# A change to a kernel

A Trainium2 kernel in raw Bass. Each change is traced through the code before it is run; then its result is given, and at the end why.

## The inputs

From the reference program:

~~~python
D_MODEL = 1024
BATCH = 1
SEQ = 512
DEPTH = 1
CHUNK = 64
N_META = 16
Q_BLOCK = 128
HEAD_DIM = 64
ROPE_DIM = HEAD_DIM // 4
ROPE_THETA = 500000.0
SB_HEADS = 8
DSA_HEADS = 8
KV_LATENT = 128
NOPE_DIM = HEAD_DIM - ROPE_DIM
IDX_HEADS = 8
IDX_DIM = 64
TOPK_MAX = 256
N_GROUPS = 4
EXP_PER_GROUP = 8
N_EXPERTS = N_GROUPS * EXP_PER_GROUP
TOP_E = 2
D_EXPERT = 512
EXPERT_BLOCK = 128
NORM_EPS = 1e-6
SB_W = SB_HEADS * HEAD_DIM
DSA_W = DSA_HEADS * HEAD_DIM
SPLITS = (SB_W, SB_W, SB_W, DSA_W, KV_LATENT, ROPE_DIM, IDX_HEADS * IDX_DIM, IDX_DIM, IDX_HEADS, D_MODEL, D_MODEL)
IN_WIDTH = 3 * SB_W + DSA_W + KV_LATENT + ROPE_DIM + IDX_HEADS * IDX_DIM + IDX_DIM + IDX_HEADS + 2 * D_MODEL
D_MIX = D_MODEL
CONV_CH = D_MIX // 2
CONV_GROUPS = 8
CONV_K = 3
N_HEADS = 8
N_KV_HEADS = 2
ATTN_WIDTH = N_HEADS * HEAD_DIM
KV_WIDTH = N_KV_HEADS * HEAD_DIM
IN_WIDTH_2 = 3 * CONV_CH + ATTN_WIDTH + 2 * KV_WIDTH
WINDOW = 128
BLOCK = 128
N_BUCKETS = 32
MAX_DISTANCE = 128
def setup_inputs(seed=0):
    out = dict(first_inputs(seed))
    for name, value in second_inputs(seed + 1).items():
        if name != "x":
            out[name + "_2"] = value
    return out
def setup_inputs(seed=0):
    import zlib
    import numpy as np
    out = dict(_drawn_inputs(seed))
    spreads = {}
    factors = {'b_group': 2.943,
     'b_router': 2.982,
     'q_norm_g_2': 4.786,
     'k_norm_g_2': 4.656,
     'sinks_2': 200.0}
    for name, (base, spread) in spreads.items():
        noise = np.random.default_rng([zlib.crc32(name.encode()), seed]).standard_normal(out[name].shape)
        drawn = base * np.exp(spread * noise) if base else spread * noise
        out[name] = jnp.asarray(drawn.astype(out[name].dtype))
    for name, factor in factors.items():
        out[name] = (out[name] * factor).astype(out[name].dtype)
    return out
~~~

## The kernel

This version passes the check below. Parts that the changes do not touch are left out, as marked.

~~~python
import numpy as np
import concourse.bass as bass
from concourse import mybir
from concourse.alu_op_type import AluOpType as ALU
from contextlib import ExitStack
from functools import partial
F32 = mybir.dt.float32
F32R = mybir.dt.float32r
U32 = mybir.dt.uint32
I32 = mybir.dt.int32
F16 = mybir.dt.float16
ACT = mybir.ActivationFunctionType
AX = mybir.AxisListType.X
# ... lines 14 to 20 left out
        self.sem, self.by, self.n, self.at, self.total = sem, by, 0, {}, None
# ... lines 22 to 40 left out
    def then_inc(self, sem, value):
        return self
# ... lines 43 to 47 left out
    def wait_ge(self, sem, value):
        if value > self.seen.get(id(sem), 0):
            self.seen[id(sem)] = value
            if not self.counting:
                self.eng.wait_ge(sem, value)
# ... lines 53 to 93 left out
O_WORK = 47360
# ... lines 95 to 107 left out
        self.ac = counter(name + "_act") if "ac" in has else None
        self.dv = counter(name + "_dve") if "dv" in has else None
        self.po = counter(name + "_pool") if "po" in has else None
# ... lines 111 to 120 left out
def build(nc, A, ctx):
    with nc.sbuf_tensor("arena", [128, ARENA], F32) as AR:
        pass
    PS = ctx.enter_context(nc.psum_tensor("psum", [128, 8, 512], F32))
# ... lines 125 to 131 left out
    def alias(off, words):
        if (off, words) not in names:
            with ExitStack() as before:
                if off:
                    before.enter_context(nc.sbuf_tensor(f"before_{off}_{words}", [128, off], F32))
# ... lines 137 to 141 left out
    def at(off, n):
        return AR[:, off:off + n]
    def at3(off, a, b):
        return AR[:, off:off + a * b].rearrange("p (a b) -> p a b", a=a)
    def short(off, n):
        return AR[:, off:off + n // 2].bitcast(F16)
# ... lines 148 to 152 left out
    CST = at(O_CST, C_N)
# ... lines 154 to 161 left out
    IO = CST[:, C_IOTA:C_IOTA + 128]
# ... lines 163 to 168 left out
    OW = O_WORK
# ... lines 170 to 340 left out
    def split_upper(ac, i):
        raw, there = proj_raw(i)
# ... lines 343 to 346 left out
    def split_lower(dv, i):
        raw, there = proj_raw(i)
# ... lines 349 to 483 left out
    def proj_dv(dv):
        step[0] = 0
# ... lines 486 to 490 left out
        def pair(x):
# ... lines 492 to 584 left out
    S = Stage(counter, "stick", "pe ac dv po")
# ... lines 586 to 693 left out
        ac.activation(e, e, ACT.Exp, scale=-1.0).then_inc(*S.ac())
        ac.wait_ge(*S.ac.now())
        ac.activation(e, e, ACT.Ln, bias=1.0).then_inc(*S.ac(*name))
# ... lines 697 to 720 left out
    step = [0]
    def sums(dv, count):
        for _ in range(count):
# ... lines 724 to 766 left out
        po.affine_select(out=x, in_=x, pattern=[[1, 128]], compare_op=ALU.is_gt, fill=0.0,
                         base=0, channel_multiplier=-1).then_inc(*S.po(*name))
# ... lines 769 to 807 left out
    def sparse_pe(pe):
# ... lines 809 to 826 left out
        def index(n):
            nk, np_, w = keys_of(n)
            for j in range(4):
                for i in range(np_):
                    for x in range(2):
                        p0, b = 64 * x, 2 * x + i
                        claim(b)
                        ins = pe.matmul(PS[:, b, 0:w], QI[p0:p0 + 64, j, 128 * n:128 * n + 128],
                                        (KID if x else KIX)[p0:p0 + 64, i * w:i * w + w], True, True)
                        if i == np_ - 1:
                            ins.then_inc(*D.pe("index", n, 2 * j + x))
                        bank[b] = D.ac["index", n, 2 * j + x]
# ... lines 839 to 889 left out
    def sparse_ac(ac):
# ... lines 891 to 898 left out
        def index(n):
            nk, np_, w = keys_of(n)
            for h in range(8):
                b = 2 * (h % 2)
                if n or h > 1:
                    ac.wait_ge(*(D.dv["score", n, h - 2] if h > 1 else D.dv["score", n - 1, h + 6]))
                ac.wait_ge(*D.pe["index", n, h])
                ac.activation(RS[h % 2][:, 0:nk].rearrange("p (a b) -> p a b", a=np_), PS[:, b:b + np_, 0:w], ACT.Relu).then_inc(
                    *D.ac("index", n, h))
# ... lines 908 to 912 left out
        before = None
        for n in range(4):
            nk, _, _ = keys_of(n)
# ... lines 916 to 945 left out
    def sparse_dv(dv):
        def view(n, x):
            nk, np_, _ = keys_of(n)
# ... lines 949 to 961 left out
        def best(n):
            nk, _, _ = keys_of(n)
# ... lines 964 to 979 left out
        for _ in best(0):
            pass
        before = None
# ... lines 983 to 1049 left out
    def split_up(ac, i):
        raw, there, kk = up_raw(i)
# ... lines 1052 to 1055 left out
    def split_rest(dv, i):
        raw, there, kk = up_raw(i)
# ... lines 1058 to 1326 left out
        def own():
            dv.wait_ge(*R.dv.now())
# ... lines 1329 to 1453 left out
        po.indirect_dma_start(out=XR[g % 2], out_offset=None, in_=xu,
                              in_offset=bass.IndirectOffsetOnAxis(ap=XI[:, g:g + 1].bitcast(U32), axis=0),
                              bounds_check=T - 1, oob_is_err=False).then_inc(*d_x[g % 2]("x", g))
    def store_y(po, s, x, inc):
        po.indirect_dma_start(out=yb, out_offset=bass.IndirectOffsetOnAxis(ap=YI[:, s:s + 1].bitcast(U32), axis=0),
                              in_=YS[x], in_offset=None, bounds_check=4 * T + 127, oob_is_err=False).then_inc(*inc)
# ... lines 1460 to 1472 left out
    def place(i, kk):
# ... lines 1474 to 1735 left out
    def combine_ac(ac):
        def first(n):
# ... lines 1738 to 1758 left out
    X = XT[:, :, META:TK]
# ... lines 1760 to 1813 left out
        def own():
            dv.wait_ge(*FN.dv.now())
# ... lines 1816 to 1843 left out
        def own():
            dv.wait_ge(*FN.dv.now())
# ... lines 1846 to 1891 left out
    def splits_ac(ac):
        made = [0]
        def ahead(j):
            while made[0] < min(j, 26):
                i = made[0]
                made[0] += 1
                raw, there = mix_raw(i)
# ... lines 1899 to 1903 left out
    def splits_dv(dv):
        made = [0]
        def ahead(j):
            while made[0] < min(j, 26):
                i = made[0]
                made[0] += 1
                raw, there = mix_raw(i)
# ... lines 1911 to 1920 left out
    def mix_pe(pe):
        final_pe(pe)
        before = [None] * 8
# ... lines 1924 to 1926 left out
        def product(j, b, ks, rows, there):
# ... lines 1928 to 1977 left out
        def turned(n):
            kc0, _ = width(n)
# ... lines 1980 to 1990 left out
        def values(n):
            kc0, _ = width(n)
# ... lines 1993 to 2041 left out
        def there(k):
# ... lines 2043 to 2049 left out
        before[3] = F.dv["score", 3]
# ... lines 2051 to 2058 left out
        before[0], before[1], before[2], before[6] = F.dv["mean", 3], F.dv["normed", 3], F.dv["normed", 3], F.ac["y square", 3]
# ... lines 2060 to 2077 left out
    def mix_ac(ac):
# ... lines 2079 to 2094 left out
        def exponentials(n):
            kc0, _ = width(n)
# ... lines 2097 to 2102 left out
        def turned(n):
            kc0, _ = width(n)
# ... lines 2105 to 2172 left out
    def mix_dv(dv):
        ahead = splits_dv(dv)
        def own():
            dv.wait_ge(*F.dv.now())
# ... lines 2177 to 2195 left out
        def score(n):
# ... lines 2197 to 2206 left out
            dv.tensor_reduce(ST[:, 0:8], sc, AX, ALU.max, negate=True).then_inc(*F.dv())
# ... lines 2208 to 2211 left out
        def turned(n):
            kc0, _ = width(n)
# ... lines 2214 to 2239 left out
        def split(r):
            for y in range(2):
                v = parts(YZ[y], 2)[:, :, :, 128 * r:128 * r + 128]
                dv.wait_ge(*F.ac["y split", r, y])
                dv.tensor_tensor(v[:, 1], YT2[:, 2 * y:2 * y + 2, 128 * r:128 * r + 128], v[:, 0].bitcast(F32),
                                 ALU.subtract).then_inc(*(F.dv("y split", r) if y else F.dv()))
        def conv_split(i):
            v = parts(HCR[i], 2)
            dv.wait_ge(*F.ac["conv split", i])
            dv.tensor_tensor(v[:, 1], YC[:, 2 * i:2 * i + 2, :], v[:, 0].bitcast(F32), ALU.subtract).then_inc(
# ... lines 2250 to 2301 left out
    N3, K = Stage(counter, "norm3", "pe ac dv"), Stage(counter, "keys", "pe ac dv")
    d_keys, d_xs, d_hl, d_hrest, d_xl = (dma_counter(x) for x in ("keys", "xs", "hl", "hrest", "xl"))
    H2 = at3(OW, 8, T)
    KEYS = at3(O_TEMP + 1536, 16, 128)
    xs = nc.dram_tensor("xs", [128, 8, 512], F32, kind="Internal").ap()
    hs = nc.dram_tensor("hs", [128, 8, 512], F32, kind="Internal").ap()
    DT, SMALL_T = 320, 64
# ... lines 2309 to 2314 stand in the diff
    OG = [O_TEMP, 0]
    assert o <= 2 * O_TEMP
# ... lines 2317 to 2332 stand in the diff
    SF3 = TI[:, 0:2].rearrange("p n h k -> p (n h k)").rearrange("p (h k) -> p h k", h=16)
    EQ3 = [x.rearrange("p (h k i) -> p h k i", h=4, k=16) for x in (at(O_IT, 1024), at(O_IT + 1536 + 1024 + 128 + 512, 1024))]
    NUM3 = PI[2].rearrange("p h k -> p (h k)")
# ... lines 2336 to 2345 left out
    NUM2 = at(OW + 4096, 128)
    NUMF = at(OW + 4352, 128)
    PX2 = at(OW + 4224, 128)
    EQS = [short(x, 2048).rearrange("p (s g a t) -> p s g a t", s=2, g=4, t=2) for x in (OW, OW + 2048, O_IT)]
# ... lines 2350 to 2360 stand in the diff
    FH = [alias(O_TEMP + 9216 + 1024 * k, 1024) for k in range(5)] + [alias(O_EQ + 1024 * k, 1024) for k in range(3)]
    WQH = [alias(O_TEMP, 1024), alias(O_EQ + 3072, 1024)]
    o = O_TEMP + 9216 + 5 * 1024
# ... lines 2364 to 2367 left out
    FP = [at(RING + 2048 + DT * i, DT) for i in range(6)] + [at(DT * i, DT) for i in range(2)]
    es = nc.dram_tensor("es", [128, 8 * DT], F32, kind="Internal").ap()
    FIRST_IN = ((0,), (1, 2), (3, 4), (5, 6), (7,))
    FIRST_SPLIT = {4: 0, 6: 1, 7: 2, 10: 3, 11: 4, 13: 5, 14: 6}
    d_fu = [dma_counter(f"first{i}") for i in range(5)]
# ... lines 2373 to 2382 left out
    def norm3_sums(pe, i):
        pe.wait_ge(*N3.ac["square", i])
        for n in range(4):
            first = i == 0 and n == 0
            ins = pe.matmul(PS[:, 3, 0:4] if first else PS[:, 3, n:n + 1], SQ8[i][:, 128 * n:128 * n + 128],
                            CST[:, C_SEL + 127:C_SEL + 131] if first else NEG[:, 0:1], first, i == 7 and n == 3)
# ... lines 2389 to 2392 left out
    def keys_sp(sp):
# ... lines 2394 to 2399 left out
        for x, those in enumerate(FIRST_IN):
            if x:
                sp.wait_ge(*K.pe["q", x - 1, 3])
# ... lines 2403 to 2405 left out
        wait_all(sp, K)
        sp.wait_ge(*d_xs["hs"])
        sp.wait_ge(*Y.ac["out", 5])
        sp.dma_start(out=es[:, 0:6 * DT], in_=at(RING + 2048, 6 * DT)).then_inc(*d_es())
        sp.wait_ge(*Y.ac["out", 7])
        sp.dma_start(out=es[:, 6 * DT:8 * DT], in_=at(0, 2 * DT)).then_inc(*d_es())
    def keys_pe(pe):
        def scores(c):
            i, f = c // 4, c % 4
            pe.wait_ge(*K.ac["q", i, f])
            if i:
                pe.wait_ge(*K.ac["s", c - 4])
            if c == 0:
                pe.wait_ge(*d_keys.end())
            for n in range(4):
                ins = pe.matmul(PS[:, 4 + f, 128 * n:128 * n + 128], QP[i % 2][:, f, 128 * n:128 * n + 128],
                                KEYS[:, c, :], True, True)
            ins.then_inc(*K.pe("s", c))
        pe.wait_ge(*N3.dv["scale"])
        over_rows(pe, 4, RR[:, 0:4]).then_inc(*N3.pe("scale"))
        for c in range(16):
            i, f = c // 4, c % 4
            if i:
                pe.wait_ge(*K.ac["q", i - 1, f])
            w = [x[:, :].rearrange("p (k b) -> p k b", k=8) for x in (WQH[c % 2], query_lower(c))]
            pe.wait_ge(*Y.ac["wq", c])
            for k in range(8):
                pe.wait_ge(*Y.ac["rows", k])
                pe.matmul(PS[:, f, :], w[0][:, k, :], query_rows(k)[:, 0, :], k == 0, False)
            pe.wait_ge(*Y.po["wq", c])
            for k in range(8):
                pe.matmul(PS[:, f, :], w[1][:, k, :], query_rows(k)[:, 0, :], False, False)
            for k in range(8):
                pe.wait_ge(*K.dv["rows", k])
                ins = pe.matmul(PS[:, f, :], w[0][:, k, :], query_rows(k)[:, 1, :], False, k == 7)
            ins.then_inc(*K.pe("q", i, f))
# ... lines 2442 to 2444 left out
        for u in range(8):
            pe.wait_ge(*Y.po["lower", u])
            if u > 2:
                pe.wait_ge(*Y.ac["out", u - 3])
            else:
                pe.wait_ge(*K.ac["q", 3, u])
            w = [x[u][:, :].rearrange("p (k b) -> p k b", k=8) for x in (FUH, FUL)]
            for k in range(8):
                hv = query_rows(k)[:, :, 0:DT]
                for i, (x, y) in enumerate(THREE):
                    ins = pe.matmul(PS[:, u % 3, 0:DT], w[x][:, k, :], hv[:, y, :], k == 0 and i == 0, k == 7 and i == 2)
            ins.then_inc(*Y.pe("product", u))
        wait_all(pe, K)
        pe.wait_ge(*d_xs["hs"])
    def out_first(ac, u):
        ac.wait_ge(*Y.pe["product", u])
        ac.activation(FP[u], PS[:, u % 3, 0:DT], ACT.Copy).then_inc(*Y.ac("out", u))
    def keys_ac(ac):
        def scores(c):
            if c > 1:
                ac.wait_ge(*K.dv["best", c - 2])
            ac.wait_ge(*K.pe["s", c])
            ac.activation(SS[c % 2], PS[:, 4 + c % 4, :].rearrange("p (a b) -> p a b", a=4), ACT.Copy).then_inc(*K.ac("s", c))
        def first_split(u):
            ac.wait_ge(*first_there(u))
            ac.activation(FUH[u][:, :], at(FU[u] + 1024, 1024), ACT.Copy).then_inc(*Y.ac("upper", u))
# ... lines 2471 to 2513 left out
    def keys_dv(dv):
        def own():
            dv.wait_ge(*K.dv.now())
# ... lines 2517 to 2520 left out
        def pairs(h):
            return [(CU[:, n, :], CV[:, n, :], TV[:, n, h, :], TI[:, n, h, :]) for n in range(4)]
        def top16(items, *name):
            own()
            for src, _, v, _ in items:
                dv.max(v[:, 0:8], src).then_inc(*K.dv())
            own()
            for src, _, v, x in items:
                dv.max_index(x[:, 0:8].bitcast(U32), v[:, 0:8], src).then_inc(*K.dv())
            for src, tmp, v, _ in items:
                dv.match_replace(tmp, v[:, 0:8], src, -3.0e38).then_inc(*K.dv())
            own()
            for _, tmp, v, _ in items:
                dv.max(v[:, 8:16], tmp).then_inc(*K.dv())
            own()
            for k, (_, tmp, v, x) in enumerate(items):
                dv.max_index(x[:, 8:16].bitcast(U32), v[:, 8:16], tmp).then_inc(
                    *(K.dv(*name) if k == len(items) - 1 else K.dv()))
# ... lines 2539 to 2546 left out
        for k in range(8):
            dv.wait_ge(*Y.ac["rows", k])
            dv.scalar_tensor_tensor(query_rows(k)[:, 1], H2[:, k, :], MOD[:, 24 + k:25 + k], query_rows(k)[:, 0].bitcast(F32),
                                    ALU.add, ALU.subtract).then_inc(*K.dv("rows", k))
        for c in range(16):
            dv.wait_ge(*K.ac["s", c])
# ... lines 2553 to 2555 left out
            if c > 2 and c % 2:
                dv.wait_ge(*Y.po["sums", c // 2 - 1])
                cands = pairs(c // 2 - 1)
            mine = [(SS[c % 2][:, n, :], TM[:, n, :], SV[:, n, c, :], SI[:, n, c, :]) for n in range(4)]
            top16(mine + cands, "best", c)
        top16(sums(7), "best", 16)
        own()
        dv.tensor_copy(SF, SI.bitcast(U32)).then_inc(*K.dv("index"))
        wait_all(dv, K)
    def keys_po(po):
        def query_rest(c):
            po.wait_ge(*Y.ac["wq", c])
            po.tensor_tensor(query_lower(c)[:, :], query_raw(c), WQH[c % 2][:, :].bitcast(F32), ALU.subtract).then_inc(
                *Y.po("wq", c))
        def first_rest(u):
            po.wait_ge(*Y.ac["upper", u])
            po.tensor_tensor(FUL[u][:, :], at(FU[u] + 1024, 1024), FUH[u][:, :].bitcast(F32), ALU.subtract).then_inc(
                *Y.po("lower", u))
        def sums(h):
            po.wait_ge(*K.dv["best", 2 * h + 1])
            pair_sums(po, h, lambda last: Y.po("sums", h) if last else Y.po())
# ... lines 2577 to 2587 left out
        wait_all(po, K)
        po.wait_ge(*d_xs["hs"])
    G = Stage(counter, "gather", "pe ac dv po")
    d_gd = [[dma_counter(f"gd{i}{j}") for j in range(4)] for i in range(2)]
    d_small = dma_counter("small")
    d_first = dma_counter("first")
    SPL = [alias(2048 * i, 2048) for i in range(5)]
    FB = 10240 + 2048
    GG_W = 2 * DT + SMALL_T
    assert FB + 8 * DT <= FB + 3072 == 15360
# ... lines 2598 to 2600 left out
    H2R = at3(o, 8, DT)
    GSL = [o + 4 * DT * i for i in range(2)]; o += 8 * DT
# ... lines 2603 to 2608 left out
    HSR = [alias(o + 4 * DT * i, 4 * DT) for i in range(4)]; o += 16 * DT
# ... lines 2610 to 2615 left out
    o = OW
    GE = [at(o + DT * i, DT) for i in range(3)]; o += 3 * DT
# ... lines 2618 to 2620 left out
    ROWS_OF = [at(x, 1024) for x in [o, o + 1024] + rows]
    H2S = at3(o, 8, 512 - DT)
    assert o + 2048 <= 52624
    LEAD = 2
    QUADS_OF = (32, 32, 16)
    FIRST = (0, 32, 64, 80)
# ... lines 2627 to 2633 stand in the diff
    def tile_of(q4):
        return min(q4 // 32, 2)
    def g_of(m):
        w = 4 * QUADS_OF[m]
        return AR[:, OG[m % 2]:OG[m % 2] + 128 * w].rearrange("p (a t r) -> p a t r", a=32, r=4)
# ... lines 2639 to 2644 stand in the diff
        there = PS[:, 6, 256:512] if n == 1 else PS[:, 7, 0:256]
        return there.bitcast(F16).rearrange("p (s t) -> p s t", s=4)
    def of_oct(o8):
        m = tile_of(2 * o8)
# ... lines 2649 to 2662 stand in the diff
                ins = pe.transpose(turned16(n)[:, s, :], (IAB16 + WHL)[s], ID16)
# ... lines 2664 to 2669 stand in the diff
            for x4 in range(QUADS_OF[m]):
                q4 = FIRST[m] + x4
                o8, b = q4 // 2, q4 % 6
                i = o8 % NB
# ... lines 2674 to 2677 left out
                    pe.wait_ge(*G.ac["g", q4 - 6])
                for x in range(4):
                    t = 4 * (q4 % 2) + x
                    for part in (UPW, LOW):
# ... lines 2682 to 2690 stand in the diff
            if n == 2:
                ac.wait_ge(*G.dv["pxs"])
                ac.activation(PXS, PXS, ACT.Exp).then_inc(*G.ac("pxs"))
        def weighted(o8):
# ... lines 2695 to 2697 left out
            for x in range(2):
                ac.activation(UPW[i][:, 3, :, x], EQS[i][:, 0, 3, :, x], ACT.Copy, scale=WSC[:, 0, o8, x:x + 1]).then_inc(
                    *(G.ac("hot", o8) if x and not low else G.ac()))
            for x in range(low):
# ... lines 2702 to 2711 stand in the diff
            for x4 in range(QUADS_OF[m]):
                q4 = FIRST[m] + x4
                if q4 % 2 == 0 and q4 // 2 + LEAD < OCTS:
                    weighted(q4 // 2 + LEAD)
# ... lines 2716 to 2721 left out
                ac.activation(g_of(m)[:, :, 4 * x4:4 * x4 + 4, :], PS[:, q4 % 6, :].rearrange("p (x a r) -> p a x r", x=4, r=4),
                              ACT.Copy, scale=1.0 / ONE16).then_inc(*G.ac("g", q4))
                if q4 == EARLY_SPLIT:
                    split_act(ac, 0)
# ... lines 2726 to 2781 stand in the diff
            own()
            dv.reciprocal(SMX, SMX).then_inc(*G.dv())
            yield
            own()
            dv.tensor_tensor(PX, PX, SMX.unsqueeze(2).to_broadcast([128, 8, 16]), ALU.mult).then_inc(*G.dv())
            yield
            flat = PX.rearrange("p h k -> p (h k)")
            own()
            dv.tensor_scalar(WHL[0], flat, ONE16, None, ALU.mult).then_inc(*G.dv())
# ... lines 2791 to 2819 stand in the diff
            yield
            dv.wait_ge(*G.pe["turn", n])
            t0, w = 128 * n, 4 * QUADS_OF[n]
            if n == 2:
                dv.tensor_copy(IDXT.bitcast(U32), PS[:, 7, 448:512]).then_inc(*G.dv())
# ... lines 2825 to 2831 stand in the diff
            dv.wait_ge(*G.dv["it", m])
            if o8 >= NB:
                dv.wait_ge(*G.pe["g", 2 * (o8 - NB) + 1])
            for s in range(2):
                dv.tensor_tensor(EQS[i][:, s], IO2.rearrange("p (a t) -> p a t", t=2).unsqueeze(1).to_broadcast([128, 4, 128, 2]),
                                 there[:, s].unsqueeze(2).to_broadcast([128, 4, 128, 2]), ALU.is_equal).then_inc(
                    *(G.dv("eq8", o8) if s else G.dv("first8", o8)))
# ... lines 2839 to 2848 stand in the diff
        equal(0)
        equal(1)
        weighted(0)
        for m in range(3):
            for x4 in range(QUADS_OF[m]):
# ... lines 2854 to 2859 left out
                n, step = chosen_in(q4)
                if step == 0:
                    following = choice(n)
                next(following, None)
                if q4 == ROWS_AT:
                    dv.wait_ge(*d_hl["h"])
                    for y in range(4):
                        hv = hs_parts(y)
                        dv.wait_ge(*G.ac["h", y])
# ... lines 2869 to 2886 stand in the diff
            for x4 in range(QUADS_OF[m]):
                q4 = FIRST[m] + x4
                if q4 % 2 == 0 and q4 // 2 + LEAD < OCTS:
# ... lines 2890 to 2896 stand in the diff
    AHEAD = 3
    UNITS = dense_units()
    LOOP, TAIL = UNITS[:-3], (125, 126, 127)
# ... lines 2900 to 2910 left out
    ROWS_IN_TURN = []
# ... lines 2912 to 2918 left out
    def unit(kind, x):
        return UNITS.index((kind, x))
# ... lines 2921 to 2925 left out
    def g_piece(sp, p):
        sp.dma_start(out=at(GSL[p % 2], 4 * DT), in_=gd[:, p].rearrange("p t r -> p (t r)")).then_inc(*ring[3 + p % 2]("g", p))
    def g_slice(x):
        return at(GSL[(x // 4) % 2], 4 * DT).rearrange("p (t r) -> p t r", r=4)[:, :, x % 4]
    TURNED_ROWS = [at(O_TEMP + 2048 + 1024 * i, 1024) for i in range(3)]
    def dense_sp(sp):
        def write(m, q, t0=0, n=None):
            n = 4 * QUADS_OF[m] if n is None else n
            a0 = 2 if m == 2 and q == 0 else 8 * q
            last = t0 + n == 4 * QUADS_OF[m]
            sp.dma_start(out=gd[:, a0:8 * q + 8, 128 * m + t0:128 * m + t0 + n, :], in_=g_of(m)[:, a0:8 * q + 8, t0:t0 + n, :]).then_inc(
# ... lines 2937 to 2942 left out
        sp.dma_start(out=H2R, in_=hs[:, :, 0:DT]).then_inc(*d_hl("h"))
# ... lines 2944 to 2960 left out
        sp.dma_start(out=at(FB, 8 * DT), in_=es).then_inc(*d_first())
# ... lines 2962 to 2967 left out
        sp.dma_start(out=H2S, in_=hs[:, :, DT:512]).then_inc(*d_hrest("rest"))
# ... lines 2969 to 2995 left out
        sp.dma_start(out=out[:, :, DT:T], in_=X[:, :, DT:T]).then_inc(*d_out())
        for n in (0, 2, 1):
            t0, t1 = 128 * n, min(128 * n + 128, DT)
            for h in range(2):
                sp.wait_ge(*E.dv["x", n, 4 * h + 3])
                sp.dma_start(out=out[:, 4 * h:4 * h + 4, t0:t1], in_=X[:, 4 * h:4 * h + 4, t0:t1]).then_inc(*d_out())
# ... lines 3002 to 3006 left out
    def dense_po(po):
# ... lines 3008 to 3010 left out
        for i, (kind, k, c) in enumerate(ROWS_IN_TURN):
# ... lines 3012 to 3018 left out
            if i >= len(ROWS_OF):
                was, before, _ = ROWS_IN_TURN[i - len(ROWS_OF)]
# ... lines 3021 to 3144 left out
    def dense_ac(ac):
        def split(j):
            split_act(ac, j)
        def product(x):
# ... lines 3149 to 3161 left out
        product(2)
        product(3)
        upper(1, gated(1))
        for x in range(4, 8):
            product(x)
            if x < 6:
                upper(x - 2, gated(x - 2))
        for j, (kind, x) in enumerate(UNITS):
# ... lines 3170 to 3177 left out
            if kind == "u":
# ... lines 3179 to 3182 left out
                ac.activation(e, PS[:, 7, 0:DT], ACT.Gelu_apprx_tanh).then_inc(*E.ac("gelu", x))
# ... lines 3184 to 3197 left out
    def dense_dv(dv):
        def split(j):
# ... lines 3200 to 3203 left out
            dv.tensor_tensor(s[:, 1024:2048], at(RAW[(j // 2) % 3] + 1024 * (j % 2), 1024), s[:, 0:1024].bitcast(F32),
                             ALU.subtract).then_inc(*E.dv("split", j))
# ... lines 3206 to 3210 left out
        def product(x):
            e, p = at(FB + DT * x, DT), x // 4
            dv.wait_ge(*E.ac["gelu", x])
            dv.tensor_tensor(e[:, 256:DT], e[:, 256:DT], g_of(2)[:, p, :, x % 4], ALU.mult).then_inc(*E.dv())
            dv.wait_ge(*ring[3 + p]["g", p])
            dv.tensor_tensor(e[:, 0:256], e[:, 0:256], at3(G_FIRST[p], 256, 4)[:, :, x % 4], ALU.mult).then_inc(*E.dv("weighted", x))
        def lower(x, e):
            gg = gg_of(x)
            dv.wait_ge(*E.ac["gg", x])
            dv.tensor_tensor(gg[:, 1, :], e, gg[:, 0, :].bitcast(F32), ALU.subtract).then_inc(*E.dv("gg", x))
        def choice():
            def own():
                dv.wait_ge(*E.dv.now())
            ti = TI[:, 3].bitcast(U32)
            weights = PXS.rearrange("p (h k) -> p h k", h=8)
            io16 = IO[:, 0:16].unsqueeze(1).unsqueeze(1).to_broadcast([128, 4, 16, 16])
            dv.tensor_scalar(PI[3].bitcast(U32), ti, 3, None, ALU.logical_shift_right).then_inc(*E.dv())
            dv.tensor_scalar(PI[1].bitcast(U32), ti, 2, None, ALU.logical_shift_right).then_inc(*E.dv())
            yield
            own()
            dv.tensor_copy(PI[0], PI[3].bitcast(U32)).then_inc(*E.dv())
            dv.tensor_copy(PI[1], PI[1].bitcast(U32)).then_inc(*E.dv())
            dv.tensor_copy(PI[2], ti).then_inc(*E.dv())
            yield
            own()
            dv.tensor_scalar(PI[0], PI[0], -1.0, 0.0, ALU.add, ALU.max).then_inc(*E.dv())
            own()
            dv.scalar_tensor_tensor(PI[0], PI[1], -6.0, PI[0], ALU.add, ALU.max).then_inc(*E.dv())
            yield
            own()
            dv.scalar_tensor_tensor(PI[0], PI[2], -48.0, PI[0], ALU.add, ALU.max).then_inc(*E.dv())
            own()
            dv.tensor_scalar(PI[1], PI[0], 8.0, 8.0, ALU.mult, ALU.add).then_inc(*E.dv())
            dv.tensor_scalar(PI[3], PI[0], 4.0, 24.0, ALU.mult, ALU.add).then_inc(*E.dv())
            yield
            own()
            dv.scalar_tensor_tensor(PI[1], PI[0], 16.0, PI[1], ALU.mult, ALU.min).then_inc(*E.dv())
            own()
            dv.scalar_tensor_tensor(PI[3], PI[0], 48.0, PI[3], ALU.add, ALU.min).then_inc(*E.dv())
            yield
            own()
            dv.tensor_tensor(PI[1], PI[1], PI[3], ALU.min).then_inc(*E.dv())
            own()
            dv.tensor_tensor(PI[1], PI[2], PI[1], ALU.subtract).then_inc(*E.dv())
            yield
            dv.tensor_reduce(SMX, weights, AX, ALU.add).then_inc(*E.dv())
# ... lines 3257 to 3259 left out
            dv.tensor_tensor(weights, weights, SMX.unsqueeze(2).to_broadcast([128, 8, 16]), ALU.mult).then_inc(*E.dv())
            yield
            for i, (s, h) in enumerate(PARTS):
                eq = EQ3[i % 2]
                own()
                dv.tensor_tensor(eq, io16, PI[s][:, h:h + 4].unsqueeze(3).to_broadcast([128, 4, 16, 16]),
# ... lines 3266 to 3272 stand in the diff
                yield
            own()
            dv.scalar_tensor_tensor(NUM3, IAB[0], 128.0, IAB[1], ALU.mult, ALU.add).then_inc(*E.dv())
            own()
            dv.tensor_copy(IDX.bitcast(U32), NUM3).then_inc(*E.dv("idx", 3))
            yield
        split(0)
        wait_all(dv, G)
        product(0)
        split(1)
        product(1)
        lower(0, at(FB, DT))
        product(2)
        lower(1, at(FB + DT, DT))
        split(2)
        product(3)
        for x in range(4, 8):
            if x < 6:
                lower(x - 2, at(FB + DT * (x - 2), DT))
            product(x)
        third = choice()
        for j, (kind, x) in enumerate(UNITS):
# ... lines 3295 to 3298 left out
            if j == 0:
                dv.wait_ge(*d_hrest["rest"])
                dv.tensor_copy(H2T2.rearrange("p (k c t) -> p k c t", k=8, c=2),
                               H2S[:, :, 0:FEW].unsqueeze(2).to_broadcast([128, 8, 2, FEW])).then_inc(*E.dv("twice"))
# ... lines 3303 to 3308 left out
            for k in FEW_DOTS.get(j, []):
                row, there = rows_of("few dot", k, 0)
                dv.wait_ge(*E.ac["few rows"])
                dv.wait_ge(*there)
                dv.tensor_tensor_reduce(row, row, H2T2, 1.0, 0.0, ALU.mult, ALU.add, Z2[:, k:k + 1]).then_inc(*E.dv("few dot", k))
            for k in DOTS.get(j, []):
                row, there = rows_of("dot", k, 0)
                dv.wait_ge(*E.ac["rows"])
                dv.wait_ge(*there)
                dv.tensor_tensor_reduce(row, row, H2T, 1.0, 0.0, ALU.mult, ALU.add, ZS[:, k:k + 1]).then_inc(*E.dv("dot", k))
            for k in SUMS.get(j, []):
                row, there = rows_of("sum", k, 0)
                dv.wait_ge(*there)
# ... lines 3322 to 3338 left out
            if j + 2 in ROUND:
# ... lines 3340 to 3343 left out
                dv.scalar_tensor_tensor(W32[r % 4], IO[:, 0:32].unsqueeze(1).to_broadcast([128, 2, 32]), float(r),
                                        WT.rearrange("p (c j) -> p c j", c=2)[:, :, r:r + 1].to_broadcast([128, 2, 32]),
                                        ALU.is_equal, ALU.mult).then_inc(*E.dv("w32", r))
            if j in FOLD:
# ... lines 3348 to 3350 left out
                for k in range(8):
                    c = 128 * (k % 4)
                    src = PS[:, 6, c + 64 * (k // 4):c + 64 * (k // 4) + 64] if few else PS[:, 6 + k // 4, c:c + 128]
                    dst = X[:, k, DT:DT + FEW] if few else X[:, k, DT + FEW:T]
# ... lines 3355 to 3359 left out
        def folded(n):
            dv.wait_ge(*E.pe["turned", n])
            for k in range(8):
                if n == 2:
                    src, dst = PS[:, 4, 64 * k:64 * k + 64], X[:, k, 256:DT]
# ... lines 3365 to 3502 left out
~~~

## The check

Each version is built for the chip and then run in the instruction-level simulator with its race detector on. The run must end, and the outputs must be finite and agree with the reference within bounds. A version can fail by a data race, a semaphore race, a deadlock, NaN or inf, wrong values, a read of memory that it has not written, or a refusal by the build. The simulator fills memory that was never written with NaN and refuses most reads of bytes that still belong to an earlier tile. The race detector takes semaphore waits and drains, with what follows from them, as order. Queue order serves between TensorE's matmuls and transposes, except in the row-tile case below; on another engine it does not order a compute instruction's write after an earlier compute instruction's read, whatever the distance. It also counts as data races, when nothing orders them, two engines on one PSUM bank and 32-partition quadrant, reads included; two matmuls from different row tiles of one tiling mode into one bank and quadrant; and two Pool instructions in which different Q7 cores both read or both write the same 16 partitions, the cores being counted from each operand's start partition. A wait on an engine's compute instruction covers its earlier compute instructions. Most reads of SBUF or PSUM bytes last written under another tensor's name are refused, padding included.

## Change 1, to the kernel above

~~~diff
--- before.py
+++ after.py
@@ -2309,6 +2309,7 @@
     gd = nc.dram_tensor("gd", [128, 32, DT, 4], F32, kind="Internal").ap()
     o = O_TEMP + 1536
     o += 2048
+    O_QP = o
     QP = [at3(o + 2048 * i, 4, T) for i in range(2)]; o += 4096
     SS = [at3(o + 512 * i, 4, 128) for i in range(2)]; o += 1024
     TM = at3(o, 4, 128); o += 512
@@ -2317,16 +2318,18 @@
     o = 2 * O_TEMP
     SV = at(o, 1024).rearrange("p (n h k) -> p n h k", n=4, h=16); o += 1024
     SI = at(o, 1024).rearrange("p (n h k) -> p n h k", n=4, h=16); o += 1024
-    SF = at(o, 1024).rearrange("p (n h k) -> p n h k", n=4, h=16); o += 1024
+    SF = short(o, 1024).rearrange("p (n h k) -> p n h k", n=4, h=16); o += 1024
     CU, CV = at3(o, 4, 64), at3(o + 256, 4, 64); o += 512
     O_EQ = o
-    EQ = [at(o + 2048 * i, 2048).rearrange("p (h k i) -> p h k i", h=8, k=16) for i in range(2)]; o += 4096
-    EQ_FIRST = [q.rearrange("p a b -> p (a b)").rearrange("p (h k i) -> p h k i", h=8, k=16) for q in QP]
+    o += 4096
+    OWN, EQ = ([[short(x + y + 1024 * i, 2048).rearrange("p (i a) -> p i a", i=16) for i in range(2)] for x in (O_QP, O_EQ)]
+               for y in (0, 2048))
     O_IT = o
     o += 1536
     TV, TI = (at(o + 512 * i, 512).rearrange("p (n h k) -> p n h k", n=4, h=8) for i in range(2)); o += 1024
     PX = at3(o, 8, 16); o += 128
-    PI = [at3(o + 128 * i, 8, 16) for i in range(4)]; o += 512
+    PI = [at3(o + 128 * i, 8, 16) for i in range(4)]
+    PH = [short(o + x, 128) for x in (0, 64, 256, 320)]; o += 512
     O_NA = o; o += 1024
     O_IAB = o
     IAB = [at(o + 128 * i, 128) for i in range(2)]; o += 256
@@ -2350,11 +2353,12 @@
     UPW, LOW = ([short(x + 512 * y, 1024).rearrange("p (g a t) -> p g a t", g=4, t=2) for x, y in places]
                 for places in (((OW + 1024, 0), (OW + 3072, 0), (O_IT + 1024, 0)), ((OW + 1024, 1), (OW + 3072, 1), (O_NA, 0))))
     IO2 = short(O_NA + 512, 256)
-    IAB16 = [short(OW + 4864 + 64 * i, 128) for i in range(2)]
-    WHL = [short(OW + 4992 + 64 * i, 128) for i in range(2)]
+    IAB16 = [short(OW + 5024 + 64 * i, 128) for i in range(2)]
+    WHL = [short(O_IAB + 64 * i, 128) for i in range(2)]
+    IOR = short(O_IAB + 128, 128).rearrange("p (i a) -> p i a", i=16)
     WSC = at(OW + 4480, 160).rearrange("p (s o x) -> p s o x", s=2, x=2)
-    LOWS = short(OW + 4640, DT)
-    ID16 = short(OW + 4800, 128)
+    PARTS16 = short(OW + 4640, 2 * DT).rearrange("p (s t) -> p s t", s=2)
+    ID16 = short(OW + 4960, 128)
     ONE16 = 32768.0
     WQ = (0, 2, 3, 1)
     Y = Stage(counter, "first products", "pe ac po")
@@ -2627,7 +2631,7 @@
     QUADS = 80
     CHOICE = {1: 0, 2: 32}
     EARLY_SPLIT = QUADS - 4
-    EXPS, PICK, TURN, ROWS_AT = 0, (9, 10, 11, 12), 20, 75
+    EXPS, PICK, OWN_AT, SUM, TURN, ROWS_AT = 0, (9, 10, 11, 12), 4, 16, 18, 75
     def chosen_in(q4):
         n = max(n for n in CHOICE if CHOICE[n] <= q4)
         return n, q4 - CHOICE[n]
@@ -2639,6 +2643,8 @@
     def hs_parts(y):
         return HSR[y][:, :].rearrange("p (s k t) -> p s k t", s=2, k=2)
     OCTS = QUADS // 2
+    def codes_of(n):
+        return PS[:, 6, 128:384] if n == 1 else PS[:, 7, 0:256]
     def low_by_scalar(o8):
         return 2 if o8 % 2 else 0
     def turned16(n):
@@ -2649,14 +2655,23 @@
         t0 = 8 * o8 - 128 * m
         return m, turned16(m)[:, :, t0:t0 + 8].rearrange("p s (g t) -> p s g t", g=4)
     PARTS = ((0, 0), (0, 4), (1, 0), (1, 4))
-    def own_indices(n, s, h):
-        v = (SF[:, n] if n < 3 else SF3).rearrange("p (h s) k -> p h s k", s=2)
+    IPARTS = ((0, 0), (0, 8), (1, 0), (1, 8))
+    def own_indices(s, h):
+        v = SF3.rearrange("p (h s) k -> p h s k", s=2)
         return v[:, h:h + 4, s, :].unsqueeze(2).to_broadcast([128, 4, 16, 16])
     def gather_pe(pe):
+        def codes(n):
+            pe.wait_ge(*G.ac["identity"])
+            for s in range(2):
+                for i in range(16):
+                    pe.wait_ge(*(G.po if n else G.dv)["own", n, s, i - i % 8])
+                    ins = pe.matmul(codes_of(n)[:, 128 * s:128 * s + 128], ID16, EQ[n > 0][s][:, i, :], i == 0, i == 15)
+            ins.then_inc(*G.pe("codes", n))
         def turn(n):
-            pe.wait_ge(*(G.dv["codes", n] if n < 2 else G.dv["number", n]))
+            pe.wait_ge(*G.ac["codes", n])
             pe.wait_ge(*G.dv["split", n])
-            pe.wait_ge(*G.ac["identity"])
+            if n == 2:
+                pe.wait_ge(*G.dv["number", n])
             if n:
                 pe.wait_ge(*G.dv["it", n - 1])
             for s in range(4):
@@ -2664,6 +2679,7 @@
             if n == 2:
                 ins = pe.transpose(PS[:, 7, 384:512], NUMF, IDENT)
             ins.then_inc(*G.pe("turn", n))
+        codes(0)
         turn(0)
         pe.wait_ge(*Y.ac["out", 7])
         for m in range(3):
@@ -2682,9 +2698,23 @@
                         ins = pe.matmul(PS[:, b, 128 * x:128 * x + 128], EQS[i][:, 1, t // 2, :, t % 2], part[i][:, t // 2, :, t % 2], part is UPW, part is LOW)
                 ins.then_inc(*G.pe("g", q4))
                 n, step = chosen_in(q4)
+                if step == SUM:
+                    codes(n)
                 if step == TURN:
                     turn(n)
     def gather_ac(ac):
+        def own(n):
+            if n:
+                ac.wait_ge(*Y.pe["product", 7])
+            if n == 2:
+                ac.wait_ge(*G.po["own", 1, 1, 8])
+            for s, i in IPARTS:
+                ac.activation(OWN[n > 0][s][:, i:i + 8].rearrange("p i (h k) -> p i h k", h=8),
+                              SF[:, n].rearrange("p (h s) i -> p s i h", s=2)[:, s, i:i + 8].unsqueeze(3).to_broadcast([128, 8, 8, 16]),
+                              ACT.Copy).then_inc(*G.ac("own", n, s, i))
+        def codes(n):
+            ac.wait_ge(*G.pe["codes", n])
+            ac.activation(short(OW + 5024, 256), codes_of(n), ACT.Copy).then_inc(*G.ac("codes", n))
         def exps(n):
             ac.wait_ge(*G.dv["px", n])
             ac.activation(PX, PX, ACT.Exp).then_inc(*G.ac("px", n))
@@ -2702,10 +2732,16 @@
                 ac.activation(LOW[i][:, 3, :, x], EQS[i][:, 0, 3, :, x], ACT.Copy, scale=WSC[:, 1, o8, x:x + 1]).then_inc(
                     *(G.ac("hot", o8) if x else G.ac()))
         ac.activation(IO2.rearrange("p (a t) -> p a t", t=2), IO.unsqueeze(2).to_broadcast([128, 128, 2]), ACT.Copy).then_inc(*G.ac())
+        ac.activation(IOR, IO[:, 0:16].unsqueeze(2).to_broadcast([128, 16, 8]), ACT.Copy).then_inc(*G.ac())
         ac.activation(ID16, IDENT, ACT.Copy).then_inc(*G.ac("identity"))
+        out_first(ac, 4)
+        out_first(ac, 5)
+        ac.wait_ge(*K.dv["index"])
+        own(0)
+        out_first(ac, 6)
+        out_first(ac, 7)
         exps(0)
-        for u in range(4, 8):
-            out_first(ac, u)
+        codes(0)
         for o8 in range(LEAD):
             weighted(o8)
         for m in range(3):
@@ -2726,56 +2762,77 @@
                 n, step = chosen_in(q4)
                 if step == EXPS:
                     exps(n)
+                if step == OWN_AT:
+                    own(n)
+                if step == SUM + 1:
+                    codes(n)
                 if q4 == ROWS_AT:
                     ac.wait_ge(*d_hl["h"])
                     ac.wait_ge(*G.dv["number", 2])
                     for y in range(4):
                         ac.activation(hs_parts(y)[:, 0], H2R[:, 2 * y:2 * y + 2, :], ACT.Copy).then_inc(*G.ac("h", y))
     def gather_dv(dv):
-        io = PS[:, 6, 0:128]
-        io16 = io[:, 0:16].unsqueeze(1).unsqueeze(1).to_broadcast([128, 4, 16, 16])
+        io = PS[:, 6, 0:16]
         def own():
             dv.wait_ge(*G.dv.now())
+        def pairs(n):
+            for s, i in IPARTS:
+                eq, mine = EQ[n > 0][s][:, i:i + 8, :], OWN[n > 0][s][:, i:i + 8, :]
+                own()
+                if n:
+                    dv.tensor_tensor(eq, PH[s].unsqueeze(1).to_broadcast([128, 8, 128]), io[:, i:i + 8].unsqueeze(2).to_broadcast([128, 8, 128]),
+                                     ALU.is_equal).then_inc(*G.dv("eq", n, s, i))
+                    yield
+                else:
+                    dv.tensor_tensor(eq.rearrange("p i (b a) -> p i b a", a=8),
+                                     PH[s].rearrange("p (b a) -> p b a", a=8).unsqueeze(1).to_broadcast([128, 8, 16, 8]),
+                                     IOR[:, i:i + 8].unsqueeze(2).to_broadcast([128, 8, 16, 8]), ALU.is_equal).then_inc(*G.dv())
+                    dv.wait_ge(*G.ac["own", n, s, i])
+                    own()
+                    dv.tensor_tensor(eq, eq, mine, ALU.mult).then_inc(*G.dv("own", n, s, i))
         def choice(n):
             if n == 2:
                 own()
                 dv.tensor_tensor(PXS.rearrange("p (h k) -> p h k", h=8), TV[:, 3], TV[:, 3, :, 0:1].to_broadcast([128, 8, 16]),
                                  ALU.subtract).then_inc(*G.dv("pxs"))
                 dv.tensor_copy(SF3, SF[:, 3]).then_inc(*G.dv())
-            ti = TI[:, n].bitcast(U32)
-            eq = EQ if n else EQ_FIRST
+            ti = TI[:, n].rearrange("p h k -> p (h k)").bitcast(U32)
+            eighths, quarters = (PI[k].rearrange("p h k -> p (h k)").bitcast(U32) for k in (3, 1))
+            first, second, place, bound = PH
             own()
             dv.tensor_tensor(PX, TV[:, n], TV[:, n, :, 0:1].to_broadcast([128, 8, 16]), ALU.subtract).then_inc(*G.dv("px", n))
             own()
-            dv.tensor_scalar(PI[3].bitcast(U32), ti, 3, None, ALU.logical_shift_right).then_inc(*G.dv())
-            dv.tensor_scalar(PI[1].bitcast(U32), ti, 2, None, ALU.logical_shift_right).then_inc(*G.dv())
+            dv.tensor_scalar(eighths, ti, 3, None, ALU.logical_shift_right).then_inc(*G.dv())
+            dv.tensor_scalar(quarters, ti, 2, None, ALU.logical_shift_right).then_inc(*G.dv())
             yield
             own()
-            dv.tensor_copy(PI[0], PI[3].bitcast(U32)).then_inc(*G.dv())
-            dv.tensor_copy(PI[1], PI[1].bitcast(U32)).then_inc(*G.dv())
-            dv.tensor_copy(PI[2], ti).then_inc(*G.dv())
+            dv.tensor_copy(first, eighths).then_inc(*G.dv())
+            dv.tensor_copy(second, quarters).then_inc(*G.dv())
+            dv.tensor_copy(place, ti).then_inc(*G.dv())
             yield
             own()
-            dv.tensor_scalar(PI[0], PI[0], -1.0, 0.0, ALU.add, ALU.max).then_inc(*G.dv())
-            own()
-            dv.scalar_tensor_tensor(PI[0], PI[1], -6.0, PI[0], ALU.add, ALU.max).then_inc(*G.dv())
+            dv.tensor_scalar(first, first, -1.0, 0.0, ALU.add, ALU.max).then_inc(*G.dv())
+            own()
+            dv.scalar_tensor_tensor(first, second, -6.0, first, ALU.add, ALU.max).then_inc(*G.dv())
             yield
             own()
-            dv.scalar_tensor_tensor(PI[0], PI[2], -48.0, PI[0], ALU.add, ALU.max).then_inc(*G.dv())
-            own()
-            dv.tensor_scalar(PI[1], PI[0], 8.0, 8.0, ALU.mult, ALU.add).then_inc(*G.dv())
-            dv.tensor_scalar(PI[3], PI[0], 4.0, 24.0, ALU.mult, ALU.add).then_inc(*G.dv())
+            dv.scalar_tensor_tensor(first, place, -48.0, first, ALU.add, ALU.max).then_inc(*G.dv())
+            own()
+            dv.tensor_scalar(second, first, 8.0, 8.0, ALU.mult, ALU.add).then_inc(*G.dv())
+            dv.tensor_scalar(bound, first, 4.0, 24.0, ALU.mult, ALU.add).then_inc(*G.dv())
             yield
             own()
-            dv.scalar_tensor_tensor(PI[1], PI[0], 16.0, PI[1], ALU.mult, ALU.min).then_inc(*G.dv())
-            own()
-            dv.scalar_tensor_tensor(PI[3], PI[0], 48.0, PI[3], ALU.add, ALU.min).then_inc(*G.dv())
+            dv.scalar_tensor_tensor(second, first, 16.0, second, ALU.mult, ALU.min).then_inc(*G.dv())
+            own()
+            dv.scalar_tensor_tensor(bound, first, 48.0, bound, ALU.add, ALU.min).then_inc(*G.dv())
             yield
             own()
-            dv.tensor_tensor(PI[1], PI[1], PI[3], ALU.min).then_inc(*G.dv())
-            own()
-            dv.tensor_tensor(PI[1], PI[2], PI[1], ALU.subtract).then_inc(*G.dv())
+            dv.tensor_tensor(second, second, bound, ALU.min).then_inc(*G.dv())
+            own()
+            dv.tensor_tensor(second, place, second, ALU.subtract).then_inc(*G.dv())
             yield
+            if n == 0:
+                yield from pairs(n)
             dv.wait_ge(*G.ac["px", n])
             own()
             dv.tensor_reduce(SMX, PX, AX, ALU.add).then_inc(*G.dv())
@@ -2791,29 +2848,13 @@
             own()
             dv.scalar_tensor_tensor(WHL[1], flat, ONE16, WHL[0], ALU.mult, ALU.subtract).then_inc(*G.dv("split", n))
             yield
-            for s, h in PARTS:
-                own()
-                dv.tensor_tensor(eq[s][:, h:h + 4], io16, PI[s][:, h:h + 4].unsqueeze(3).to_broadcast([128, 4, 16, 16]),
-                                 ALU.is_equal).then_inc(*G.dv("eq", n, s, h))
-                yield
             if n:
-                yield
-                yield
-            for s, h in PARTS:
-                if n or s or h:
-                    dv.wait_ge(*G.po["eq", n, s, h])
-                else:
-                    own()
-                    dv.tensor_tensor(eq[s][:, h:h + 4], eq[s][:, h:h + 4], own_indices(n, s, h), ALU.mult).then_inc(*G.dv())
-                own()
-                dv.tensor_reduce(IAB[s].rearrange("p (h k) -> p h k", h=8)[:, h:h + 4], eq[s][:, h:h + 4], AX, ALU.add).then_inc(
-                    *G.dv("pair", n, s, h))
-                yield
-            own()
-            dv.tensor_copy(short(OW + 4864, 256), at(O_IAB, 256)).then_inc(*G.dv("codes", n))
+                yield from pairs(n)
+                for _ in range(5):
+                    yield
             if n == 2:
-                own()
-                dv.scalar_tensor_tensor(NUMF, IAB[0], 128.0, IAB[1], ALU.mult, ALU.add).then_inc(*G.dv("number", n))
+                dv.wait_ge(*G.ac["codes", n])
+                dv.scalar_tensor_tensor(NUMF, IAB16[0], 128.0, IAB16[1], ALU.mult, ALU.add).then_inc(*G.dv("number", n))
                 own()
                 dv.tensor_copy(NUM2.bitcast(U32), NUMF).then_inc(*G.dv("idx", n))
                 dv.tensor_copy(PX2, PX.rearrange("p h k -> p (h k)")).then_inc(*G.dv("px2"))
@@ -2825,7 +2866,7 @@
             o0 = t0 // 8
             dv.tensor_copy(WSC[:, :, o0:o0 + w // 8, :], turned16(n)[:, 2:4, 0:w].rearrange("p s (o x) -> p s o x", x=8)[:, :, :, 6:8]).then_inc(
                 *G.dv())
-            dv.tensor_copy(LOWS[:, t0:t0 + w], turned16(n)[:, 3, 0:w]).then_inc(*G.dv("it", n))
+            dv.tensor_copy(PARTS16[:, :, t0:t0 + w], turned16(n)[:, 2:4, 0:w]).then_inc(*G.dv("it", n))
             yield
         def equal(o8):
             i, (m, there) = o8 % NB, of_oct(o8)
@@ -2839,10 +2880,10 @@
         def weighted(o8):
             i, (m, there) = o8 % NB, of_oct(o8)
             dv.wait_ge(*G.dv["first8", o8])
-            dv.tensor_tensor(UPW[i][:, 0:3], EQS[i][:, 0, 0:3], there[:, 2, 0:3].unsqueeze(2).to_broadcast([128, 3, 128, 2]),
+            dv.tensor_tensor(UPW[i][:, 1:3], EQS[i][:, 0, 1:3], there[:, 2, 1:3].unsqueeze(2).to_broadcast([128, 2, 128, 2]),
                              ALU.mult).then_inc(*G.dv("hot", o8))
         dv.wait_ge(*K.ac["s", 14])
-        dv.tensor_copy(io, IO).then_inc(*G.dv())
+        dv.tensor_copy(io, IO[:, 0:16]).then_inc(*G.dv())
         for _ in choice(0):
             pass
         dv.wait_ge(*G.ac["identity"])
@@ -2869,18 +2910,19 @@
                         dv.tensor_tensor(hv[:, 1], H2R[:, 2 * y:2 * y + 2, :], hv[:, 0].bitcast(F32), ALU.subtract).then_inc(
                             *G.dv("h", y))
     def gather_po(po):
-        def pick(n, s, h):
-            po.wait_ge(*G.dv["eq", n, s, h])
-            eq = EQ if n else EQ_FIRST
-            po.tensor_tensor(eq[s][:, h:h + 4], eq[s][:, h:h + 4], own_indices(n, s, h), ALU.mult).then_inc(*G.po("eq", n, s, h))
+        def pick(n, s, i):
+            po.wait_ge(*G.dv["eq", n, s, i])
+            po.wait_ge(*G.ac["own", n, s, i])
+            eq = EQ[n > 0][s][:, i:i + 8, :]
+            po.tensor_tensor(eq, eq, OWN[n > 0][s][:, i:i + 8, :], ALU.mult).then_inc(*G.po("own", n, s, i))
         def weighted(o8):
             i, w = o8 % NB, 4 - low_by_scalar(o8) // 2
             po.wait_ge(*G.dv["first8", o8])
             po.tensor_tensor(LOW[i][:, 0:w], EQS[i][:, 0, 0:w],
-                             LOWS[:, 8 * o8:8 * o8 + 2 * w].rearrange("p (g t) -> p g t", t=2).unsqueeze(2).to_broadcast([128, w, 128, 2]),
+                             PARTS16[:, 1, 8 * o8:8 * o8 + 2 * w].rearrange("p (g t) -> p g t", t=2).unsqueeze(2).to_broadcast([128, w, 128, 2]),
+                             ALU.mult).then_inc(*G.po())
+            po.tensor_tensor(UPW[i][:, 0], EQS[i][:, 0, 0], PARTS16[:, 0, 8 * o8:8 * o8 + 2].unsqueeze(1).to_broadcast([128, 128, 2]),
                              ALU.mult).then_inc(*G.po("hot", o8))
-        for s, h in PARTS[1:]:
-            pick(0, s, h)
         for o8 in range(LEAD):
             weighted(o8)
         for m in range(3):
@@ -2890,7 +2932,7 @@
                     weighted(q4 // 2 + LEAD)
                 n, step = chosen_in(q4)
                 if step in PICK:
-                    pick(n, *PARTS[PICK.index(step)])
+                    pick(n, *IPARTS[PICK.index(step)])
     E = Stage(counter, "dense", "pe ac dv")
     d_out = dma_counter("out")
     d_rows = [dma_counter(f"rows{i}") for i in range(len(ROWS_OF))]
@@ -3266,7 +3308,7 @@
                                  ALU.is_equal).then_inc(*E.dv())
                 yield
                 own()
-                dv.tensor_tensor(eq, eq, own_indices(3, s, h), ALU.mult).then_inc(*E.dv())
+                dv.tensor_tensor(eq, eq, own_indices(s, h), ALU.mult).then_inc(*E.dv())
                 yield
                 own()
                 dv.tensor_reduce(IAB[s].rearrange("p (h k) -> p h k", h=8)[:, h:h + 4], eq, AX, ALU.add).then_inc(*E.dv())
~~~

### Trace

Step 1. Hunks in order.
- 2309/2317: names `O_QP`; makes `SF` fp16; replaces `EQ`/`EQ_FIRST` by fp16 `OWN` and `EQ` over the QP area (index 0) and `O_EQ` (index 1); adds `PH` over PI[0] and PI[2].
- 2350: moves `IAB16` to OW+5024, `WHL` to O_IAB, adds `IOR` at O_IAB+128, replaces `LOWS` by `PARTS16` at OW+4640, moves `ID16` to OW+4960.
- 2627 to 2649: new schedule constants, `codes_of` (bank 6 columns 128:384 or bank 7 columns 0:256), `IPARTS`, `own_indices` kept for n = 3.
- gather_pe: `codes(n)`, sixteen accumulating matmuls per side, before `turn(n)`.
- gather_ac: `own(n)`, `codes(n)`, the `IOR` write, out_first split around own(0).
- gather_dv: `io` is 16 columns; `pairs(n)`; fp16 index arithmetic; reductions removed; `UPW` rows 1:3 only.
- gather_po: `pick` multiplies by OWN; row 0 of `UPW` moves here.
- dense choice: `own_indices(s, h)`.

Step 2. Extents. `short(off, n)` takes n//2 words. OWN[0] is O_QP+0 and +1024, EQ[0] O_QP+2048 and +3072: 4096 words, exactly the two QP tiles. The index-1 pair fills the 4096 words at O_EQ. WSC ends at OW+4640, PARTS16 takes 320 words to 4960, ID16 64 to 5024, IAB16 128 to 5152. OW+5152 = 52512, below the 52624 in `assert o + 2048 <= 52624`. The old top was OW+5120; whether some left-out name owns the 32 added words is not printed. WHL fills O_IAB to +128 and IOR +128 to +192, inside the 256 words of IAB, which is otherwise used only by choice(3) in the dense stage.

Step 3. Does a QP byte get overwritten while a score matmul reads it? ACT's own(0) follows `ac.wait_ge(*K.dv["index"])`, which comes after best 15 and so after every score. DVE's EQ[0] writes come after its own `wait_all(dv, K)`. Both are ordered.

Step 4. g_of(0) starts at O_TEMP with 16384 words and covers QP. The first write is by ACT after `codes(0)`, which waits for `G.pe["codes", 0]`; PE waited for all four `G.dv["own", 0, s, ...]`, so both EQ[0] and OWN[0] have been read. Nothing is left open there.

Step 5. Index-1 buffers lie on FH[5..7] and WQH[1], other tensor names. own(1) waits for `Y.pe["product", 7]`, the last reader. DVE's eq writes for n = 1 follow `dv.wait_ge(*G.ac["px", 1])`, and ACT issued that exp after out_first(7), which waits for the same product. All bytes read there are written first under the arena name. The order holds.

Step 6. Reuse for n = 2: own(2) waits for `G.po["own", 1, 1, 8]`, the last read of OWN[1]. DVE's eq for n = 2 comes after `dv.wait_ge(*G.pe["turn", 1])`, and PE's turn(1) follows codes(1), so EQ[1] was read. Pool's pick waits for both the eq and the own of its part. These close.

Step 7. PSUM. codes(0) writes bank 7, columns 0:256; ACT reads them, then turn(0) waits for `G.ac["codes", 0]`. codes(1) writes bank 6 columns 128:384 while DVE reads tile 0 from bank 7; PE has waited for Pool's four products, hence for DVE's eq reads of `io` in bank 6. codes(2) writes bank 7 while DVE reads tile 1 and `io` in bank 6. `io`, columns 0:16, is outside all of them, and a first_mm clears bits and not data, as the Trainium skill's PSUM page states. No bank conflict is found.

Step 8. Does the new order of out_first lock? ACT: out 4, out 5, wait for index, own(0), out 6, out 7, exps(0), codes(0). PE's product 7 needs out 4 only; codes(0) needs `identity`, issued before, and DVE's products, which need own(0). own(0) needs only `K.dv["index"]`. There is no cycle.

Step 9. Values and operands. Indices up to 127 are exact in fp16, and eight ones-times-index terms give one nonzero per column, so the identity matmul sums exactly in fp32. Reading PI[3] and PI[1] as uint32 and writing PH in PI[0] and PI[2] do not overlap; `own()` separates each dependent pair. Fp16 inputs on DVE and Pool are legal.

Step 10. Who orders `IOR`? The writer is ACT at the head of gather_ac: `ac.activation(IOR, IO[:, 0:16]..., ACT.Copy).then_inc(*G.ac())`, between IO2 and ID16. The reader is DVE in pairs(0), first trip s = 0, i = 0: `own()`, then `dv.tensor_tensor(eq..., PH[s]..., IOR[:, i:i + 8]..., ALU.is_equal)`. Only after it comes `dv.wait_ge(*G.ac["own", n, s, i])`. Is there an earlier G.ac wait on DVE? `own()` is `dv.wait_ge(*G.dv.now())`, DVE's own semaphore. The lines before are `dv.wait_ge(*K.ac["s", 14])`, the copy of `io` and choice(0). In choice(0), `yield from pairs(n)` stands before `dv.wait_ge(*G.ac["px", n])`. `dv.wait_ge(*G.ac["identity"])` stands after the whole of choice(0).

Step 11. Could an earlier wait cover it indirectly? keys_dv ends with `wait_all(dv, K)`, which reaches ACT's K increments; the last named one is s 15, in keys_ac, before the G instructions of gather_ac. A wait on an engine's compute instruction covers its earlier compute instructions, not later ones. The Y.po sums that DVE waited for belong to keys_po and depend on K.dv. No printed chain reaches G.ac. ACT's engines-apart write and DVE's read of O_IAB+128.. are thus unordered. From the second trip (s = 0, i = 8) on, the own(0) wait covers IOR, because own(0) comes after it on ACT. Only the first eq is exposed, and it is exposed on every schedule as far as order by semaphore goes.

Step 12. The other new cross-engine reads: ID16 has `pe.wait_ge(*G.ac["identity"])` in codes; IAB16 on DVE has `dv.wait_ge(*G.ac["codes", n])`; PARTS16 on Pool comes behind `G.dv["first8", o8]`, which follows DVE's wait for `it`. Those are ordered.

Step 13. Forecast: the first DVE comparison of choice(0) reads IOR with no wait on ACT's write. If the read came early on the timeline it would meet unset or old bytes, but the race itself does not depend on timing. The expected first failure is a data race in SBUF. The remaining doubt is left-out code of keys_dv and of the counters, which could hold a wait reaching G.ac.

Verdict before the run: it fails with a data race (chance of passing: 10 in 100).

### Result

The version failed with a data race.

~~~text
RaceCondition: Single-core race (core 0)
READ(arena) without proper synchronization with prior op WRITE(arena) which is Activation instruction #665, but this READ is only synchronized with Activation instructions through #658.
Prior Instruction I-15448 : ACT Activation out=[dt.float16@arena_set+89600:[[106400, 128], [1, 128]]] in=[dt.float32@arena_set+46328:[[53200, 128], [1, 16], [0, 8]], 0, 1, 0] func=ActivationFunctionType.Copy  update:S[gather_act]++1
Current Instruction I-19570 : DVE TensorTensor wait:S[gather_dve]>=16 out=[dt.float16@arena_set+44032:[[106400, 128], [1, 1024]]] in=[dt.float16@arena_set+86272:[[106400, 128], [0, 8], [1, 128]], dt.float16@arena_set+89600:[[106400, 128], [8, 8], [0, 16], [1, 8]]] op=AluOpType.is_equal  update:S[gather_dve]++1
~~~

## Trying a fix

Step 10 found this fault. ACT #665, I-15448, is its unnamed `IOR` write, float16 at 89600, word 44800; DVE I-19570 is the first `is_equal` of `pairs(0)`, waiting only for `gather_dve` at 16, with ACT covered only through #658. A wait reaching the `IOR` write must precede it.

~~~diff
--- before.py
+++ after.py
@@ -2833,4 +2833,5 @@
             yield
             if n == 0:
+                dv.wait_ge(*G.ac["identity"])
                 yield from pairs(n)
             dv.wait_ge(*G.ac["px", n])
~~~

`identity` is counted by the ACT instruction right after the `IOR` write, so waiting for it covers that write before every comparison of `pairs(0)`. No cycle appears in the printed lines: ACT issues it before `own(0)`, and it needs nothing from DVE's gather work. The count is unchanged. The remaining risk is a second fault behind this one, most likely an earlier left-out owner of the words at `O_IAB` or above OW+5120. Chance of passing: 77 in 100.

The patched version passed the check.

The pass confirms that the wait on `identity` orders ACT's write of `IOR` before every comparison of `pairs(0)`, and that no second fault shows in the simulator; the patched version was not run on a chip. It is a cure and keeps the whole change. DVE also waits for the `ID16` copy, one ACT instruction more than `IOR` needs. The forecast's fear of an earlier owner at `O_IAB` or above OW+5120 rested on left-out lines and did not come true here.

## Why change 1 failed

The deciding rule is the check's: a wait on an engine's compute instruction covers its earlier compute instructions, and only waits and drains, with what follows from them, give order between engines. The Trainium skill's architecture page calls unsynced access to the same memory a real hazard, so a chip could compare against old bytes; not run. Before the change DVE compared with `io`, which it had copied itself, so its own semaphore was enough.

The trace in hindsight. Step 10 decided it, and holds. Step 11's account of the indirect routes rested partly on left-out lines of `keys_dv` and `keys_ac`; the message settles that doubt.

Step 9 is false in "eight ones-times-index terms": `for i in range(16)` accumulates sixteen matmuls per side, as step 1 said. At most one term per element is nonzero, so the exact sum stands. Step 7 is inexact in saying that PE has waited for Pool's four products before `codes(1)` writes bank 6: `codes` waits for each product just ahead of the matmuls that read it, so of those four waits only the one for the first product stands before its first matmul. The patched version keeps these lines and passed, so the simulator found no bank conflict there.

Step 2's doubt about the 32 added words up to OW+5152 is settled for the simulator by the same pass, since the patched version keeps that layout.

To carry over. When a change replaces a table that the reading engine wrote itself by one that another engine writes, look for a wait ahead of the first read in program order that covers that write, directly or through another engine that has waited for it; a wait on the reader's own semaphore that leads back to no such wait, or one placed after the read, does not order it.
